# A change to a kernel

A Trainium2 kernel in raw Bass. Each change is traced through the code before it is run; then its result is given, and at the end why.

## The inputs

From the reference program:

~~~python
D_MODEL = 1024
BATCH = 1
SEQ = 1024
DEPTH = 2
CTX_LEN = 256
GRID_W = 64
HEAD_DIM = 64
MIX_W = D_MODEL
A_HEADS = D_MODEL // (4 * HEAD_DIM)
A_DK = HEAD_DIM // 2
A_DV = HEAD_DIM
A_W = A_HEADS * HEAD_DIM
B_HEADS = 3 * D_MODEL // (8 * HEAD_DIM)
B_KV_HEADS = 2
B_W = B_HEADS * HEAD_DIM
B_KV_W = B_KV_HEADS * HEAD_DIM
C_HEADS = 3 * D_MODEL // (8 * HEAD_DIM)
C_W = C_HEADS * HEAD_DIM
WIN_H = 8
WIN_W = 16
Q_BLOCK = 128
ROPE_THETA = 10000.0
EPS = 1e-6
SPLIT_SIZES = (A_W, A_W, A_W, A_W, B_W, B_KV_W, B_KV_W, B_W, C_W, C_W, C_W, C_W)
IN_W = sum(SPLIT_SIZES)
DEPTH_2 = 1
N_META = 16
CHUNK = 128
PAD = CHUNK - N_META
SB_HEADS = 4
SB_W = SB_HEADS * HEAD_DIM
SSD_HEADS = 8
SSD_W = SSD_HEADS * HEAD_DIM
SSD_GROUPS = 2
SSD_STATE = 128
SSD_CONV = 4
SSD_CONV_DIM = SSD_W + 2 * SSD_GROUPS * SSD_STATE
HG_HEADS = 4
HG_DK = 64
HG_DV = 64
HG_W = HG_HEADS * HG_DV
D_MIX = SB_W + SSD_W + HG_W
D_FF = 4 * D_MODEL
TINY = 1e-30
_first_inputs = second_inputs
def setup_inputs(seed=0):
    out = dict(first_inputs(seed))
    for name, value in second_inputs(seed + 1).items():
        if name != "x":
            out[name + "_2"] = value
    return out
def setup_inputs(seed=0):
    import zlib
    import numpy as np
    out = dict(_drawn_inputs(seed))
    spreads = {}
    factors = {'diff_q_norm': 4.653,
     'diff_k_norm': 4.048,
     'lambda_k1': 2.908,
     'lambda_q2': 5.432,
     'lambda_k2': 6.811,
     'gqa_q_norm': 8.0,
     'gqa_k_norm': 8.0,
     'nat_q_norm': 8.0,
     'nat_k_norm': 8.0,
     'nat_rpb': 8.0,
     'ssd_D_2': 30.229}
    for name, (base, spread) in spreads.items():
        noise = np.random.default_rng([zlib.crc32(name.encode()), seed]).standard_normal(out[name].shape)
        drawn = base * np.exp(spread * noise) if base else spread * noise
        out[name] = jnp.asarray(drawn.astype(out[name].dtype))
    for name, factor in factors.items():
        out[name] = (out[name] * factor).astype(out[name].dtype)
    return out
~~~

## The kernel

This version passes the check below. Parts that the changes do not touch are left out, as marked.

~~~python
import math
from contextlib import ExitStack
import concourse.bass as bass
from concourse import mybir
ALU = mybir.AluOpType
ACT = mybir.ActivationFunctionType
F32 = mybir.dt.float32
AX = mybir.AxisListType.X
P = 128
D = 1024
KC = D // P
SEQ, CTX = 1024, 256
XT, CT = SEQ // P, CTX // P
NT = XT + CT
LAYERS = 2
# ... lines 16 to 19 left out
BANK = 512
SLOTS = 2
HD = 64
WIDE = 128
AH, BH, BKV, CH = 4, 6, 2, 6
# ... lines 25 to 27 left out
B_ORDER = (0, 3, 1, 4, 2, 5)
A_Q, A_V, G_0, G_1, B_Q, B_V, C_Q, C_K, C_V = 0, 512, 768, 1280, 1792, 2304, 2432, 2816, 3200
L2T = XT + 1
S_Q, S_V, S_Z1, S_X, S_B, S_DT, H_Q, H_I = 0, 512, 1024, 1280, 1792, 2304, 2312, 2824
SBH, SSDH, SSDG, HGH = 4, 8, 2, 4
FF = 4096
LEVELS = 7
# ... lines 35 to 41 stand in the diff
        out[name] = (at, at + n)
        at += n
    return out, at
P1, N1 = places(C1)
P2, N2 = places(C2)
def by_columns(a):
    return a.reshape(GROWS, GRID // GCOLS, GCOLS, *a.shape[1:]).swapaxes(0, 1).reshape(a.shape)
# ... lines 49 to 63 left out
def constants():
# ... lines 65 to 79 left out
    rows = lane[:, None] % 32 == np.arange(2)[None, :]
    one = np.concatenate([eye, cosA, sinA, cosB, sinB, halves, np.ones((P, P)), rows], axis=1)
    j, t = np.arange(P)[:, None], np.arange(P)[None, :]
    levels, pairs = [], []
    for n in range(LEVELS):
        b = P >> (n + 1)
        mid = (t // (2 * b)) * 2 * b + b
        upper = t >= mid
# ... lines 88 to 94 stand in the diff
    return np.ascontiguousarray(one, np.float32), np.ascontiguousarray(two, np.float32)
class Signal:
    def __init__(self, nc, name):
        self.sem, self.base, self.sent = nc.alloc_semaphore(name), 0, 0
    def inc(self, n=1):
        self.sent += n
        return self.sem, n
# ... lines 102 to 113 left out
def spread(ap, shape, axis):
    return ap.unsqueeze(axis).to_broadcast(shape)
def chained(eng, signal):
    def step(ins):
        ins.then_inc(*signal.inc())
        eng.wait_ge(*signal(signal.sent))
    return step
class Program:
    def __init__(self, nc, io):
        self.nc, self.io, self.S = nc, io, Signals(nc)
        self.out_stored = nc.alloc_semaphore("out_stored")
        self.ring = nc.alloc_sbuf_tensor("ring", [P, SLOTS, KC * BANK], F32)
        self.ps = nc.alloc_psum_tensor("ps", [P, 8, BANK], F32)
# ... lines 127 to 133 left out
    def load(self, eng, i):
# ... lines 135 to 138 left out
        dst, at = self.view(i), 0
        pieces = self.chunks[i][0]
        for n, src in enumerate(pieces):
            w = src.shape[2]
            eng.dma_start(dst[:, :, at:at + w], src).then_inc(self.loaded[i % SLOTS], 16)
# ... lines 144 to 162 left out
    S = pr.S
# ... lines 164 to 184 left out
def stage_begin(pr, t, const_src, x_rows, loads, ada_src):
    nc, S, ps = pr.nc, pr.S, pr.ps
# ... lines 187 to 189 left out
    cols = ps[:, 6, 0:32].rearrange("p (b w) -> p b w", w=2)
    spans = [(0, 0, SEQ), (1, SEQ, SEQ + CTX)]
    with nc.Block() as block:
# ... lines 193 to 203 left out
        def _(pool):
# ... lines 205 to 207 left out
            pool.dma_start(t["const"], const_src).then_inc(*S["const_in"].inc(16))
        @block.scalar
        def _(act):
# ... lines 211 to 215 left out
            act.activation(cs[:, :, 0:2], t["cols"].rearrange("p (k w) -> p k w", w=2), ACT.Silu).then_inc(*S["cs_ready"].inc())
# ... lines 217 to 232 left out
        def _(dve):
# ... lines 234 to 244 left out
            dve.tensor_scalar(ssq[:, 0:NT], ssq[:, 0:NT], 1.0 / D, EPS, ALU.mult, ALU.add).then_inc(*S["v_ready"].inc())
# ... lines 246 to 272 left out
        def _(pe):
# ... lines 274 to 282 left out
            def rows(n):
# ... lines 284 to 307 left out
def stage_project(pr, hT, chunks, work):
    nc, S, ps = pr.nc, pr.S, pr.ps
# ... lines 310 to 317 left out
    sq, nrm, rot, tmp, st = work["sq"], work["nrm"], work["rot"], work["tmp"], work["st"]
    with nc.Block() as block:
# ... lines 320 to 323 left out
        def _(pe):
# ... lines 325 to 334 left out
            for n, (c, t) in enumerate(units):
# ... lines 336 to 341 left out
                last = t == chunks[c]["tiles"][-1]
# ... lines 343 to 356 left out
        def _(act):
# ... lines 358 to 369 left out
            for n, (c, t) in enumerate(units):
                ch = chunks[c]
# ... lines 372 to 397 left out
        def _(dve):
# ... lines 399 to 402 left out
            for m, (n, c, t) in enumerate(headed):
                ch = chunks[c]
# ... lines 405 to 416 left out
                dve.tensor_tensor(nrm[:, m % 2, 0:w].rearrange("p (h d) -> p h d", d=d),
                                  ps[:, n % 2, 0:w].rearrange("p (h d) -> p h d", d=d),
                                  spread(e, [P, nh, d], 2), ALU.mult).then_inc(*S["normed"].inc())
        @block.gpsimd
        def _(pool):
# ... lines 422 to 425 left out
            for m, (n, c, t) in enumerate(headed):
                ch = chunks[c]
# ... lines 428 to 456 left out
def stage_project_turned(pr, hT, YT, plan, work, ada=None, gate=None, raw=None, silu=(), sub=None, spare=None):
    nc, S, ps = pr.nc, pr.S, pr.ps
    i0 = pr.next_use
    flat = ps[:].rearrange("p b n -> p (b n)")
# ... lines 461 to 477 left out
    sq, nrm, rot, tmp, st = work["sq"], work["nrm"], work["rot"], work["tmp"], work["st"]
    jobs = len(ada["src"]) if ada else 0
    cols = ps[:, 7, 0:4 * jobs].rearrange("p (b w) -> p b w", w=2)
    spreads = gate["n"] if gate else 0
    spans = sub["spans"] if sub else []
    with nc.Block() as block:
# ... lines 484 to 503 left out
        def _(pe):
# ... lines 505 to 527 left out
            def transposes(m):
# ... lines 529 to 533 left out
                for b in range(b0, b1):
                    at = (b - b0) * P
# ... lines 536 to 572 left out
        def _(act):
# ... lines 574 to 590 left out
            def keep(m):
# ... lines 592 to 594 left out
                at = (2 + 2 * (m % 2)) * BANK
# ... lines 596 to 629 left out
        def _(dve):
# ... lines 631 to 655 left out
            for m, (n, spec, t) in enumerate(headed):
# ... lines 657 to 670 left out
                dve.tensor_tensor(nrm[:, m % 2, 0:w].rearrange("p (h d) -> p h d", d=d),
                                  ps[:, n % 2, 0:w].rearrange("p (h d) -> p h d", d=d),
                                  spread(e, [P, nh, d], 2), ALU.mult).then_inc(*S["normed"].inc())
# ... lines 674 to 687 left out
                dve.tensor_copy(gate["to"][:, w, h * BANK:(h + 1) * BANK], ps[:, 6 + i % 2, :]).then_inc(*S["gate_kept"].inc())
# ... lines 689 to 734 left out
def stage_diff(pr, tiles, qk, V, P1, P2, PT, OA, lam, w, ident, gates):
    nc, S, ps = pr.nc, pr.S, pr.ps
    i0 = pr.next_use
    flat = ps[:].rearrange("p b n -> p (b n)")
    st, rb, ro = w["st"], w["rb"], w["ro"]
# ... lines 740 to 745 left out
    R_AT, O_AT = ps[:, TB, 0:P], ps[:, TB, P:2 * P]
# ... lines 747 to 767 left out
    place = {use: j for j, use in enumerate(uses)}
# ... lines 769 to 775 left out
    with nc.Block() as block:
# ... lines 777 to 784 left out
        def _(pe):
            def scores(i):
                t, h = units[i]
                if i >= 1:
                    pe.wait_ge(*S["exps_0"](i))
                    pe.wait_ge(*S["exps_1"](i))
                parts = [(0, 0, BANK, 0), (1, BANK, BANK, BANK), (0, 2 * BANK, CTX, SEQ)] if t < XT else [(0, 0, CTX, SEQ)]
                for half, at, width, key in parts:
                    for m in range(2):
                        r = slice(64 * m + 32 * half, 64 * m + 32 * half + 32)
                        mm = pe.matmul(flat[:, 3 * m * BANK + at:3 * m * BANK + at + width], qk[r, h, t * P:(t + 1) * P],
                                       qk[r, AH + h, key:key + width], start=True, stop=True)
                        mm.then_inc(*S[f"scored_{m}"].inc())
# ... lines 798 to 805 left out
            def weighted(pair):
# ... lines 807 to 815 left out
                for b, key in enumerate(kt):
                    for e in range(2):
                        mm = pe.matmul(O_AT[64 * e:64 * e + 64, :], V[:, key, (h + e) * HD:(h + e + 1) * HD],
                                       PT[(2 * pair + e) % 4][:, b, :], start=(b == 0), stop=(b == len(kt) - 1))
                        if b == len(kt) - 1:
                            mm.then_inc(*S["o_ready"].inc())
# ... lines 822 to 850 left out
        def keep_group(eng, i, g):
            eng.wait_ge(*S["pT_ready"](sum(ng[:i]) + g + 1))
            if i >= 4:
                eng.wait_ge(*S["o_ready"](2 * ((i - 4) // 2) + 2))
# ... lines 855 to 861 left out
        def _(act):
# ... lines 863 to 871 left out
            def pair_outputs(pair):
                act.wait_ge(*S["r_ready"](pair + 1))
                act.wait_ge(*S["o_ready"](2 * pair + 2))
# ... lines 875 to 943 left out
def gated_outputs(pr, dve, pairs, YT, gated, o_at, r_at):
    S = pr.S
# ... lines 946 to 950 left out
    def outputs(p):
        dve.wait_ge(*S["o_ready"](2 * p + 2))
        dve.wait_ge(*S["r_used"](p + 1))
        dve.tensor_tensor(gate_of(p), o_at, gated[:, p % 2, :], ALU.mult).then_inc(*S["o_used"].inc())
    return gate_recips, outputs
def spread_recips(pr, pool, n, rb, st):
    S = pr.S
# ... lines 958 to 963 left out
def stage_grouped(pr, pairs, qk, V, YT, Pb, PT, w, ident):
    nc, S, ps = pr.nc, pr.S, pr.ps
    flat = ps[:].rearrange("p b n -> p (b n)")
    st, rb, gated = w["st"], w["rb"], w["gated"]
# ... lines 968 to 970 left out
    ALL = NT * P
    SHARED = slice(2 * BANK, 3 * BANK)
    XB, YB, ZB = 5, 6, 7
    O_AT, R_AT = ps[:, ZB, 0:P], ps[:, ZB, P:2 * P]
# ... lines 975 to 985 left out
    def scored_at(p, e):
        at = e * ALL if full[p] else 3 * e * BANK
        return flat[:, at:at + nk[p] * P]
    with nc.Block() as block:
        @block.tensor
        def _(pe):
            def scores(p):
                u = pairs[p]
                def score(e, at, width, key):
                    r = slice(64 * e, 64 * e + 64)
                    return pe.matmul(flat[:, at:at + width], qk[r, u["qb"], u["qt"] * P:(u["qt"] + 1) * P],
                                     qk[r, u["kb"], key:key + width], start=True, stop=True)
                if p:
                    pe.wait_ge(*S["exps"](2 * p))
                if not full[p]:
                    score(0, 0, CTX, SEQ).then_inc(*S["scored_0"].inc())
                    score(1, 3 * BANK, CTX, SEQ).then_inc(*S["scored_1"].inc())
                    return
                score(0, 0, BANK, 0)
                score(1, ALL, CTX, 0).then_inc(*S["shared_begun"].inc())
                score(1, 3 * BANK, BANK, CTX)
                score(0, BANK, BANK, BANK).then_inc(*S["scored_0"].inc())
                score(1, 4 * BANK, BANK, CTX + BANK).then_inc(*S["scored_1"].inc())
                pe.wait_ge(*S["shared_begun"](sum(full[:p + 1])))
                score(0, 2 * BANK, CTX, SEQ).then_inc(*S["scored_shared"].inc())
# ... lines 1011 to 1025 left out
            def weighted(p):
# ... lines 1027 to 1031 left out
                for b, key in enumerate(u["tiles"]):
                    for e in range(2):
                        mm = pe.matmul(O_AT[64 * e:64 * e + 64, :], V[:, key, u["v0"] + e * HD:u["v0"] + (e + 1) * HD],
                                       PT[:, p % 2, e * nk[p] + b, :], start=(b == 0), stop=(b == nk[p] - 1))
                        if b == nk[p] - 1:
                            mm.then_inc(*S["o_ready"].inc())
# ... lines 1038 to 1048 left out
        def keep_group(eng, j):
            p, half, bank, lo, by = groups[j]
            eng.wait_ge(*S["pT_ready"](j + 1))
            if p >= 2:
                eng.wait_ge(*S["o_ready"](2 * p - 2))
# ... lines 1054 to 1082 left out
        def _(dve):
            step = chained(dve, S["dve"])
            gate_recips, outputs = gated_outputs(pr, dve, pairs, YT, gated, O_AT, R_AT)
# ... lines 1086 to 1118 left out
def stage_window(pr, pairs, qk, V, YT, Pb, PT, w, ident, bias):
    nc, S, ps = pr.nc, pr.S, pr.ps
    flat = ps[:].rearrange("p b n -> p (b n)")
    st, rb, gated = w["st"], w["rb"], w["gated"]
# ... lines 1123 to 1126 left out
    O_AT, R_AT = ps[:, YB, 0:P], ps[:, XB, 2 * P:3 * P]
    def base(p):
        return p % 2 * 3 * BANK
    def scored_at(p, e):
        if not biased[p]:
            at = base(p) + 2 * e * BANK
        else:
            at = base(p) + (BANK + CTX if e else BANK - biased[p])
        return flat[:, at:at + nk[p] * P]
    def window_at(p, e):
        at = base(p) + (2 * BANK if e else BANK - biased[p])
# ... lines 1138 to 1147 left out
    with nc.Block() as block:
        @block.tensor
        def _(pe):
            def scores(p):
                u = pairs[p]
                def score(e, out, key):
                    r = slice(64 * e, 64 * e + 64)
                    return pe.matmul(out, qk[r, u["qb"], u["qt"] * P:(u["qt"] + 1) * P],
                                     qk[r, u["kb"], key:key + out.shape[1]], start=True, stop=True)
                if p >= 2:
                    pe.wait_ge(*S["exps"](2 * p - 2))
                if not biased[p]:
                    score(0, scored_at(p, 0), SEQ).then_inc(*S["scored_0"].inc())
                    score(1, scored_at(p, 1), SEQ).then_inc(*S["scored_1"].inc())
                    return
                at = base(p) + BANK
                score(1, flat[:, at + CTX:at + 2 * CTX], SEQ).then_inc(*S["shared_begun"].inc())
                score(0, window_at(p, 0), u["near"]).then_inc(*S["scored_0"].inc())
                score(1, window_at(p, 1), u["near"]).then_inc(*S["scored_1"].inc())
                pe.wait_ge(*S["shared_begun"](windows(p)))
                score(0, flat[:, at:at + CTX], SEQ).then_inc(*S["scored_shared"].inc())
# ... lines 1169 to 1199 left out
            def weighted(p):
# ... lines 1201 to 1208 left out
                for b in range(nk[p]):
                    for e in range(2):
                        mm = pe.matmul(O_AT[64 * e:64 * e + 64, :], V[:, u["tiles"][e][b], u["v0"] + e * HD:u["v0"] + (e + 1) * HD],
                                       PT[:, p % 2, e * nk[p] + b, :], start=(b == 0), stop=(b == nk[p] - 1))
                        if b == nk[p] - 1:
                            mm.then_inc(*S["o_ready"].inc())
# ... lines 1215 to 1226 left out
        def keep_group(eng, p, g):
            lo, hi = sizes(p)[g]
            if p >= 2:
                eng.wait_ge(*S["o_ready"](2 * p - 2))
# ... lines 1231 to 1258 left out
        def _(dve):
            step = chained(dve, S["dve"])
            gate_recips, outputs = gated_outputs(pr, dve, pairs, YT, gated, O_AT, R_AT)
# ... lines 1262 to 1273 left out
            def maximum_shared(p):
# ... lines 1275 to 1278 left out
                at = base(p) + BANK
# ... lines 1280 to 1321 left out
def stage_out_turned(pr, tiles, YT, x_rows, dst_rows, gate, xt, res, nx, loads, parameters=None, lead=None):
    nc, S, ps = pr.nc, pr.S, pr.ps
# ... lines 1324 to 1326 left out
    with nc.Block() as block:
# ... lines 1328 to 1340 left out
        def _(pool):
            for dst, src in loads:
                pool.dma_start(dst, src).then_inc(*S["loads_in"].inc(16))
            if lead:
                rows, src, x = lead
                pool.memset(x, 0.0).then_inc(*S["lead_zero"].inc())
                pool.wait_ge(*S["lead_zero"](1))
                pool.dma_start(x[rows, :], src).then_inc(*S["lead_in"].inc(16))
# ... lines 1349 to 1416 left out
def norm_scale_dve(pr, dve, step, nx, q, x):
    S = pr.S
    v, e, tmp = (nx["st"][:, q % 2, i:i + 1] for i in range(3))
    dve.wait_ge(*S["x_squared"](q + 1))
    dve.tensor_scalar(v, v, 1.0 / D, EPS, ALU.mult, ALU.add).then_inc(*S["nv_ready"].inc())
# ... lines 1422 to 1426 left out
    S = pr.S
# ... lines 1428 to 1437 left out
        ins = dve.tensor_scalar(nx["put"](q, k), nx["shape"](q, pr.ps[:, 6, k * P:(k + 1) * P]), nx["scale"](q, k), nx["shift"](q, k),
                                ALU.mult, ALU.add)
# ... lines 1440 to 1443 left out
        ins = act.activation(nx["put"](q, k), nx["shape"](q, pr.ps[:, 7, (k - 4) * P:(k - 3) * P]), ACT.Identity,
                             scale=nx["scale"](q, k), bias=nx["shift"](q, k))
    ins.then_inc(*pr.S["nT_put_act"].inc())
def stage_out(pr, tiles, Y, yT, x_rows, dst_rows, xt, res, ident, hn, nx):
    nc, S, ps = pr.nc, pr.S, pr.ps
    i0 = pr.next_use
    n = len(tiles)
    OH, gain, sq, st = hn["hg"], hn["gain"], hn["sq"], hn["st"]
# ... lines 1452 to 1575 left out
def stage_mlp(pr, hT, hid, mix, x_rows, out_rows, out_sem):
    nc, S, ps = pr.nc, pr.S, pr.ps
# ... lines 1578 to 1581 left out
    steps, chunk = [], 0
    for half in range(2):
# ... lines 1584 to 1610 left out
    def tokens(half):
        at = half * BANK
# ... lines 1613 to 1615 left out
    with nc.Block() as block:
# ... lines 1617 to 1620 left out
        def _(pe):
            for q, (kind, half, pair, j, c) in enumerate(steps):
# ... lines 1623 to 1625 left out
                if kind == "up":
                    A, B, T, M = up_weights(c, j), tokens(half), Hc, Wu[:, n % 2]
# ... lines 1628 to 1645 left out
                else:
                    A, B, T, M = hidden(j, pair), down_weights(c, j), Wd[:, n % 2], Hd[:, n % 2]
# ... lines 1648 to 1691 left out
        def _(pool):
            for q, (kind, half, pair, j, c) in enumerate(steps):
                n = nth[q]
                if kind == "down":
                    B, T = down_weights(c, j), Wd[:, n % 2]
# ... lines 1697 to 1702 left out
        def _(dve):
            step = chained(dve, S["dve"])
            def mix_tokens(half):
                B, T = tokens(half), Hc
# ... lines 1707 to 1712 left out
            def mix(q):
# ... lines 1714 to 1726 left out
                else:
                    A, B, T, M = hidden(j, pair), down_weights(c, j), Wd[:, n % 2], Hd[:, n % 2]
# ... lines 1729 to 1794 left out
def stage_stick_conv(pr, qk, V, Y, c, buf, hT, convT, raw, cw, cb):
    nc, S, ps = pr.nc, pr.S, pr.ps
    i0 = pr.next_use
    steps = [(qt, kt) for qt in range(1, L2T) for kt in range(qt, -1, -1)]
# ... lines 1799 to 1808 left out
    def tap_steps():
        at, i = {}, 1
# ... lines 1811 to 1831 left out
    with nc.Block() as block:
# ... lines 1833 to 1836 left out
        def _(pe):
# ... lines 1838 to 1857 left out
            def scores(i):
                qt, kt = steps[i]
                if i >= 2:
                    pe.wait_ge(*S["minus_log_sig"](i - 1))
                for half in range(2):
                    for b in range(2):
                        r = slice(64 * half, 64 * half + 64)
                        mm = pe.matmul(ps[:, 2 * (i % 2) + half, b * P:(b + 1) * P], qk[r, 2 + b, kt * P:(kt + 1) * P],
                                       qk[r, b, qt * P:(qt + 1) * P], start=True, stop=True)
                mm.then_inc(*S["scored"].inc())
# ... lines 1868 to 1879 left out
            def weighted(i):
# ... lines 1881 to 1886 left out
                for h in range(SBH):
                    at = (h % 2) * 2 * P + (h // 2) * P
# ... lines 1889 to 1908 left out
        more = [sum(1 for x in steps[:i] if x[0] != x[1]) for i in range(n + 1)]
# ... lines 1910 to 1914 left out
        def _(act):
# ... lines 1916 to 1918 left out
            def tails(i):
                act.wait_ge(*S["scored"](i + 1))
# ... lines 1921 to 2016 left out
def stage_ssd(pr, hT, convT, Vh, Y, dt, par, c, b_):
    nc, S, ps = pr.nc, pr.S, pr.ps
    i0 = pr.next_use
    H, NH = SSDH, L2T * SSDH
    aU, xt, Bt, W, xdt, xend, st, cbm, E, t1, t2 = (b_[k] for k in ("aU", "xt", "Bt", "W", "xdt", "xend", "state", "cbm", "E",
                                                                   "t1", "t2"))
# ... lines 2023 to 2033 left out
    with nc.Block() as block:
# ... lines 2035 to 2038 left out
        def _(act):
# ... lines 2040 to 2049 left out
            flat = dt[:].rearrange("p t h -> p (t h)")
# ... lines 2051 to 2092 left out
        def _(dve):
            step = chained(dve, S["dve"])
            flat = dt[:].rearrange("p t h -> p (t h)")
            dve.tensor_tensor(dt[:], dt[:], spread(dtb, [P, L2T, H], 1), ALU.add).then_inc(*S["dt_biased"].inc())
            dve.memset(xdt[:, H * HD:], 0.0)
            dve.memset(st[:], 0.0).then_inc(*S["state_zero"].inc())
# ... lines 2099 to 2106 left out
            for i in range(L2T):
# ... lines 2108 to 2127 left out
                if i < L2T - 1:
                    if i >= 1:
                        dve.wait_ge(*S["off_done"](i))
                    else:
                        dve.wait_ge(*S["state_zero"](1))
# ... lines 2133 to 2146 left out
        def _(pe):
# ... lines 2148 to 2169 left out
            for i in range(L2T):
                ch = slice(i * P, (i + 1) * P)
# ... lines 2172 to 2224 left out
def stage_hg_project(pr, hT, qk, Kt, LF, c, work):
    nc, S, ps = pr.nc, pr.S, pr.ps
# ... lines 2227 to 2295 left out
                    ins = dve.tensor_scalar(LF[:, t, :], LF[:, t, :], c["valid"], None, ALU.mult)
                ins.then_inc(*S["f_used"].inc())
                dve.wait_ge(*S["k_exp"](t + 1))
                if t == 0:
                    step(dve.tensor_scalar(Kt[:, t, :], Kt[:, t, :], c["valid"], None, ALU.mult))
                dve.tensor_copy(rot[:, t % 2, W:2 * W], Kt[:, t, :]).then_inc(*S["k_ready"].inc())
# ... lines 2302 to 2310 stand in the diff
            def sums(i, fb):
                if 2 * i + fb >= 1:
                    pe.wait_ge(*S["decayed"](2 * i + fb))
                for q in range(3):
                    mm = pe.matmul(ps[:, q, 0:TW], LF[:, i, fb * P:(fb + 1) * P], c["levels"][:, q * TW:(q + 1) * TW],
                                   start=True, stop=True)
                mm.then_inc(*S["sums"].inc())
            def end_sums(i):
                if i >= 1:
                    pe.wait_ge(*S["state_new"](i))
                    pe.wait_ge(*S["decayed"](2 * i + 2))
                for fb in range(2):
                    mm = pe.matmul(ps[:, fb, TW:BANK], c["gt"], LF[:, i, fb * P:(fb + 1) * P], start=True, stop=True)
                mm.then_inc(*S["end_sums"].inc())
# ... lines 2325 to 2385 stand in the diff
            decay(0, 1)
            for i in range(n):
                act.wait_ge(*S["end_sums"](i + 1))
                if i >= 1:
                    act.wait_ge(*S["kend_ready"](i))
                act.activation(EE[:].rearrange("p (b n) -> p b n", b=2), ps[:, 0:2, TW:BANK], ACT.Exp)\
                   .then_inc(*S["end_decayed"].inc())
                if i + 1 < n:
                    decay(i + 1, 0)
                    decay(i + 1, 1)
        @block.gpsimd
        def _(pool):
            for i in range(n):
                if i >= 1:
                    pool.wait_ge(*S["state_sum"](i))
                pool.wait_ge(*S["end_decayed"](i + 1))
                pool.tensor_tensor(kend[:], EE[:], Kt[:, i, :], ALU.mult).then_inc(*S["kend_ready"].inc())
                if i + 1 < n:
                    nx, ch = i + 1, slice((i + 1) * P, (i + 2) * P)
                    if i >= 2:
# ... lines 2406 to 2428 stand in the diff
            q_levels(0, 1)
            for i in range(n):
                for h in range(HGH):
                    if i >= 1:
                        j = (i - 1) * HGH + h
# ... lines 2434 to 2456 stand in the diff
INPUTS = {"x": (SEQ, D), "ctx": (CTX, D), "cols": (P, 2 * KC), "w_ada": (LAYERS, D, 3 * D), "w_in": (LAYERS, D, 3584),
          "w_out": (LAYERS, D, D), "small": (LAYERS, P, 576), "mods": (P, LAYERS * 32), "rpb": (LAYERS, P, CH * RPB_W), "subln": (P, LAYERS),
          "meta": (16, D), "w_in2": (D, 3336), "w_out2": (D, D), "w_up": (D, FF), "w_down": (FF, D), "small2": (P, 1232),
          "const1": (P, N1), "const2": (P, N2)}
def by_k(w):
    return w.rearrange("(k p) n -> p k n", p=P)
def plan_weights(io):
    chunks = []
    def add(w, *pieces):
        chunks.append(([by_k(w)[:, :, a:b] for a, b in pieces], KC, sum(b - a for a, b in pieces)))
# ... lines 2467 to 2481 left out
    for half in range(2):
# ... lines 2483 to 2488 left out
def layer(pr, l, io, T, const, x_src, ctx_src, dst, nx, loads, lead=None):
    nc, S = pr.nc, pr.S
    hT, YT, small, mod = (T[k] for k in ("hT", "YT", "small", "mod"))
    last = l == LAYERS - 1
# ... lines 2493 to 2504 left out
    def project(name, blocks, v_width, plan, rot_width, roped, **more):
        s = ExitStack()
        qk = s.enter_context(nc.sbuf_tensor(f"qk_{name}_{l}", [P, blocks, NT * P], F32))
        V = s.enter_context(nc.sbuf_tensor(f"v_{name}_{l}", [P, NT, v_width], F32))
        with ExitStack() as w:
            sb = lambda nm, shape: w.enter_context(nc.sbuf_tensor(f"{nm}_{name}_{l}", shape, F32))
# ... lines 2511 to 2514 left out
    def small_work(w, name):
        sb = lambda nm, shape: w.enter_context(nc.sbuf_tensor(f"{nm}_{name}_{l}", shape, F32))
        return {"st": sb("stat", [P, 4, 10]), "rb": sb("rb", [P, 2, P]), "gated": sb("gated", [P, 2, P])}
    only_k_a = lambda t: (8, 16) if last and t >= XT else (0, 16)
    s, qk, V = project("a", 8, AH * HD, lambda qk, V: {
# ... lines 2520 to 2524 left out
    with s, ExitStack() as w:
        sb = lambda nm, shape: w.enter_context(nc.sbuf_tensor(f"{nm}_a_{l}", shape, F32))
# ... lines 2527 to 2529 left out
        with ExitStack() as v:
            three = v.enter_context(nc.sbuf_tensor(f"PT_a_{l}", [P, 3, NT, P], F32))
            PT = [three[:, 0], three[:, 1], three[:, 2], later[:, 5 * NT * P:6 * NT * P].rearrange("p (b n) -> p b n", b=NT)]
            work = {"st": v.enter_context(nc.sbuf_tensor(f"stat_a_{l}", [P, 4, 8], F32)),
                    "rb": v.enter_context(nc.sbuf_tensor(f"rb_a_{l}", [P, 2, P], F32)),
                    "ro": v.enter_context(nc.sbuf_tensor(f"ro_a_{l}", [P, 2, 2 * P], F32))}
# ... lines 2536 to 2554 left out
    s, qk, V = project("b", 4, BKV * HD, lambda qk, V: {
# ... lines 2556 to 2562 left out
    with s, ExitStack() as w:
        sb = lambda nm, shape: w.enter_context(nc.sbuf_tensor(f"{nm}_b_{l}", shape, F32))
        Pb, PT = sb("P", [P, 2, 2, NT * P]), sb("PT", [P, 2, 2 * NT, P])
        pairs = [{"qt": t, "qb": hp, "kb": 3, "v0": 0, "yk": 2 + hp, "tiles": every if t < XT else every[XT:]}
# ... lines 2567 to 2578 left out
    s, qk, V = project("c", 6, CH * HD, lambda qk, V: {
# ... lines 2580 to 2584 left out
    with s, ExitStack() as w:
        sb = lambda nm, shape: w.enter_context(nc.sbuf_tensor(f"{nm}_c_{l}", shape, F32))
        def bias(dve, u, e):
            dve.wait_ge(*S[f"bias_in_{u['qb']}"](0))
            at = 384 if u["qt"] == 0 else 640 if u["qt"] == XT - 1 else 0
# ... lines 2590 to 2596 left out
        Pb, PT = sb("P", [P, 2, 2, 5 * P]), sb("PT", [P, 2, 10, P])
        pairs = [window(hp, t) for hp in range(3) for t in queries[XT:] + queries[0:XT]]
        stage_window(pr, pairs, qk, V, YT, Pb, PT, small_work(w, "c"), ident, bias)
    with outer, ExitStack() as w:
        sb = lambda nm, shape: w.enter_context(nc.sbuf_tensor(f"{nm}_{l}", shape, F32))
        nx = {**nx, "xn": sb("xn", [P, 2, D]), "st": sb("nst", [P, 2, 4]), "ident": ident}
        stage_out_turned(pr, queries, YT, lambda t: x_src(t) if t < XT else ctx_src(t - XT), dst, lambda t: gate[:, t // XT, :],
                         sb("xt", [P, 2, D]), sb("res", [P, 2, D]), nx, loads, parameters=None if last else T,
                         lead=(*lead, sb("lead", [P, D])[:]) if lead else None)
def build(nc, io, out):
    pr = Program(nc, io)
    pr.chunks = plan_weights(io)
    x1 = nc.dram_tensor("x1", (NT * P, D), F32, kind="Internal").ap()
    x2 = nc.dram_tensor("x2", (SEQ, D), F32, kind="Internal").ap()
    x3 = nc.dram_tensor("x3", (SEQ, D), F32, kind="Internal").ap()
    def rows(ap):
# ... lines 2613 to 2619 stand in the diff
    io["spill"] = nc.dram_tensor("gates", (P, KC, NT * P), F32, kind="Internal").ap()
    c = {k: consts[:, a:b] for k, (a, b) in P2.items()}
    L2 = L2T * P
    hT2 = hT_all[:, 0:KC * L2].rearrange("p (k n) -> p k n", k=KC)
    h2T = hT_all[:, 0:KC * SEQ].rearrange("p (k n) -> p k n", k=KC)
    same = lambda q, ap: ap
    with ExitStack() as s:
        sb = lambda name, *shape: s.enter_context(nc.sbuf_tensor(name, list(shape), F32))
        T = {"hT": hT, "YT": sb("YT", P, KC, NT * P), "small": small, "lam": sb("lam", P, 8), "lamj": sb("lamj", P, 2, DIFF_D),
             "mod": sb("mod", P, LAYERS, 24, 2), "mods": sb("mods", P, LAYERS, 32), "cs": sb("cs", P, KC, 32),
             "raw": consts[:, N1:N1 + 2 * BANK].rearrange("p (a n) -> p a n", a=2), "cols": sb("cols", P, 2 * KC)[:], "subln": sb("subln", P, LAYERS),
             "gains": small[:, 128:576].rearrange("p (g d) -> p g d", d=HD)}
# ... lines 2632 to 2656 left out
    with whole, ExitStack() as s:
        sb = lambda name, *shape: s.enter_context(nc.sbuf_tensor(name, list(shape), F32))
        with ExitStack() as m:
# ... lines 2660 to 2663 left out
            V = sm("V2", P, L2T, SBH * HD + WIDE - HD)
            with nc.sbuf_tensor("convT", [P, 8, L2T * P], F32) as convT:
                with nc.sbuf_tensor("qk_sb", [P, 4, L2T * P], F32) as qk:
# ... lines 2667 to 2685 left out
                with ExitStack() as w:
                    sw = lambda nm, *shape: w.enter_context(nc.sbuf_tensor(f"{nm}_ssd", list(shape), F32))
                    NH = L2T * SSDH
                    stage_ssd(pr, hT, convT, V, Y, dt, small[:, 1208:1240], c, {
                        "aU": sw("aU", P, 2, SSDH, P), "xt": sw("xt", P, 2, BANK), "Bt": sw("Bt", P, 2, 2 * P),
                        "W": sw("W", P, SSDH, P), "xdt": sw("xdt", P, BANK + WIDE - HD), "xend": sw("xend", P, BANK), "state": sw("state", P, BANK),
                        "cbm": sw("cbm", P, 2, P), "E": sw("E", P, 3, NH), "t1": sw("t1", P, BANK), "t2": sw("t2", P, BANK),
                        "sc": sw("sc", P, 3, NH)})
            OH = sm("O_hg", P, XT, 256)
            with ExitStack() as w:
                sw = lambda nm, *shape: w.enter_context(nc.sbuf_tensor(f"{nm}_hg", list(shape), F32))
# ... lines 2697 to 2709 stand in the diff
                          c["ident"], {"hg": OH, "gain": small[:, 144:1168], "sq": sw("sq", P, 2, D), "st": sw("hst", P, 2, 3, 10)}, {
                    "put": lambda q, k: h2T[:, k, q * P:(q + 1) * P], "shape": same, "scale": lambda q, k: small[:, 8 + k:9 + k],
                    "shift": lambda q, k: 0.0, "xn": sw("xn", P, 2, D), "st": sw("nst", P, 2, 4), "ident": c["ident"]})
        hid = sb("hid", P, FF // P, BANK)
        tail = hT_all[:, KC * SEQ:KC * SEQ + 3 * BANK]
        stage_mlp(pr, h2T, hid, {
            "tokens": sb("Hc", P, 4, 4, BANK // 2), "up": sb("Wu", P, 2, 4, 4, P), "down": sb("Wd", P, 2, 4, BANK),
            "hidden": consts[:, 2 * D:2 * D + 8 * P].rearrange("p (b x n) -> p b x n", b=2, x=4),
            "sums": tail.rearrange("p (x n) -> p x n", x=3), "x": consts[:, 0:2 * D].rearrange("p (t n) -> p t n", t=2)},
            rows(x3), rows(out), pr.out_stored)
def kernel(**inputs):
# ... lines 2721 to 2726 left out
    cols = lambda v: v.reshape(-1, P).T
    wide = lambda v: _np.concatenate([v, _np.zeros(HD - v.size, v.dtype)])
    small = [_np.concatenate([tall(a[n][l]) for n in ("lambda_q1", "lambda_k1", "lambda_q2", "lambda_k2")]
# ... lines 2730 to 2766 left out
~~~

## The check

Each version is built for the chip and then run in the instruction-level simulator with its race detector on. The run must end, and the outputs must be finite and agree with the reference within bounds. A version can fail by a data race, a semaphore race, a deadlock, NaN or inf, wrong values, a read of memory that it has not written, or a refusal by the build. The simulator fills memory that was never written with NaN and refuses most reads of bytes that still belong to an earlier tile.

## Change 1, to the kernel above

~~~diff
--- before.py
+++ after.py
@@ -35,7 +35,7 @@
 ROPE_A, ROPE_B = XT * DIFF_D, XT * HD
 C1 = {"ident": P, "cosA": ROPE_A, "sinA": ROPE_A, "cosB": ROPE_B, "sinB": ROPE_B, "halves": P, "one": P, "rows": 2}
 C2 = {"ident": P, "le": P, "gt": P, "one": P, "lt": P, "ngt": P, "none": P, "valid": 1, "levels": (LEVELS + 2) * P,
-      "pairs": (LEVELS + 1) * P}
+      "pairs": LEVELS * P}
 def places(sizes):
     at, out = 0, {}
     for name, n in sizes.items():
@@ -88,7 +88,7 @@
         levels.append(np.where(upper, (j >= mid) & (j <= t), (j > t) & (j < mid)))
         pairs.append((j // (2 * b) == t // (2 * b)) & (j % (2 * b) < b) & (t % (2 * b) >= b))
     levels += [j <= t, j > t]
-    pairs.append(j == t)
+    pairs = [pairs[0] | pairs[1], *pairs[2:], j == t]
     valid = (np.arange(P) >= P - 16)[:, None]
     two = np.concatenate([eye, j <= t, j > t, np.ones((P, P)), j < t, -(1.0 * (j > t)), -np.ones((P, P)), valid]
                          + levels + pairs, axis=1)
@@ -2302,9 +2302,10 @@
     pr.end(1)
 def stage_hg(pr, qk, Kt, LF, Vh, OH, c, b_):
     nc, S, ps = pr.nc, pr.S, pr.ps
-    EX, Qt, Kl, Qg, EE, kend, Sm, st, dec = (b_[k] for k in ("EX", "Qt", "Kl", "Qg", "EE", "kend", "Sm", "state", "decay"))
+    EX, Qt, Kl, EE, kend, Sm, st, dec = (b_[k] for k in ("EX", "Qt", "Kl", "EE", "kend", "Sm", "state", "decay"))
     TW = 3 * P
     n = L2T
+    place = lambda m, fb: 2 * m + fb + 1
     with nc.Block() as block:
         @block.tensor
         def _(pe):
@@ -2325,61 +2326,71 @@
             def scores(i, fb):
                 ch = slice(i * P, (i + 1) * P)
                 j = (i - 1) * HGH + 2 * fb
+                pe.wait_ge(*S["q_levels"](place(i, fb)))
+                pe.wait_ge(*S["k_levels"](place(i - 1, fb)))
                 if j >= 2:
                     pe.wait_ge(*S["masked"](j))
-                for v in range(LEVELS + 1):
+                def score(e, rows, cols, at, k_, q_):
+                    out = ps[rows, 4 + 2 * e + at // 4, at % 4 * P + cols.start:at % 4 * P + cols.stop]
+                    return pe.matmul(out, k_, q_, start=True, stop=True)
+                low, high, all_ = slice(0, P // 2), slice(P // 2, P), slice(0, P)
+                for v in (1, 0, *range(2, LEVELS + 1)):
                     for e in range(2):
                         r = slice(64 * e, 64 * e + 64)
-                        k_, q_ = (Kl[r, i % 2, fb, v, :], Qt[r, i % 2, fb, v, :]) if v < LEVELS else (qk[r, 2 + fb, ch], qk[r, fb, ch])
-                        mm = pe.matmul(ps[:, 4 + 2 * e + v // 4, (v % 4) * P:(v % 4 + 1) * P], k_, q_, start=True, stop=True)
-                        if v == LEVELS:
-                            mm.then_inc(*S["scored"].inc())
+                        if v == 0:
+                            score(e, low, high, 0, Kl[r, i % 2, fb, 0, low], Qt[r, i % 2, fb, 0, high])
+                        elif v < LEVELS:
+                            score(e, all_, all_, v - 1, Kl[r, i % 2, fb, v, :], Qt[r, i % 2, fb, v, :])
+                        else:
+                            score(e, all_, all_, v - 1, qk[r, 2 + fb, ch], qk[r, fb, ch]).then_inc(*S["scored"].inc())
+            def outputs(i, h):
+                fb, r = h // 2, slice(64 * (h % 2), 64 * (h % 2) + 64)
+                j = (i - 1) * HGH + h
+                pe.wait_ge(*S["masked"](j + 1))
+                pe.matmul(ps[:, 3, h * P:h * P + WIDE], Sm[:, h % 2, :], Vh[:, i, h * HD:h * HD + WIDE],
+                          start=True, stop=False, skip_group_check=True)
+                if j >= 1:
+                    pe.wait_ge(*S["o_ready"](j))
+                pe.matmul(ps[:, 3, h * P:h * P + HD], Qt[r, i % 2, fb, LEVELS, :], st[r, fb, :], start=False, stop=True,
+                          skip_group_check=True).then_inc(*S["o_ready"].inc())
             sums(0, 0)
             sums(0, 1)
             for i in range(n):
                 if i >= 1:
-                    pe.wait_ge(*S["q_levels"](i + 1))
-                    pe.wait_ge(*S["k_levels"](i))
                     scores(i, 0)
                 else:
                     pe.wait_ge(*S["decayed"](2))
                 end_sums(i)
+                if i + 1 < n:
+                    pe.wait_ge(*S["end_decayed"](i + 1))
+                    sums(i + 1, 0)
                 if i >= 2:
                     pe.wait_ge(*S["o_used"](i - 1))
-                for h in range(HGH):
-                    if i >= 1:
-                        fb, r = h // 2, slice(64 * (h % 2), 64 * (h % 2) + 64)
-                        j = (i - 1) * HGH + h
-                        pe.wait_ge(*S["masked"](j + 1))
-                        o = ps[:, 3, h * P:h * P + HD]
-                        for v in range(LEVELS + 1):
-                            pe.matmul(ps[:, 3, h * P:h * P + WIDE], Sm[:, h % 2, v, :], Vh[:, i, h * HD:h * HD + WIDE],
-                                      start=(v == 0), stop=(v == LEVELS), skip_group_check=True)
-                        if j >= 1:
-                            pe.wait_ge(*S["o_ready"](j))
-                        pe.matmul(o, Qg[r, i % 2, fb, :], st[r, fb, :], start=False, stop=True, skip_group_check=True)\
-                          .then_inc(*S["o_ready"].inc())
-                    if i >= 1 and h == 0:
-                        scores(i, 1)
-                    if h < 2 and i + 1 < n:
-                        if h == 0:
-                            pe.wait_ge(*S["end_decayed"](i + 1))
-                        sums(i + 1, h)
+                if i >= 1:
+                    outputs(i, 0)
+                    scores(i, 1)
+                if i + 1 < n:
+                    sums(i + 1, 1)
+                if i >= 1:
+                    for h in range(1, HGH):
+                        outputs(i, h)
                 pe.wait_ge(*S["kend_ready"](i + 1))
                 if i + 1 < n:
                     pe.wait_ge(*S["decayed"](2 * i + 4))
                 for fb in range(2):
-                    mm = pe.matmul(ps[:, fb, TW:BANK], kend[:, fb * P:(fb + 1) * P], Vh[:, i, fb * P:(fb + 1) * P],
-                                   start=True, stop=True)
+                    for half in range(2):
+                        at = fb * P + 64 * half
+                        mm = pe.matmul(ps[64 * half:64 * half + 64, fb, TW:TW + HD], kend[:, at:at + 64], Vh[:, i, at:at + HD],
+                                       start=True, stop=True)
                 mm.then_inc(*S["state_sum"].inc())
         @block.scalar
         def _(act):
             def decay(i, fb):
                 act.wait_ge(*S["sums"](2 * i + fb + 1))
-                if fb == 0 and i >= 1:
-                    act.wait_ge(*S["q_levels"](i))
-                    if i >= 2:
-                        act.wait_ge(*S["k_levels"](i - 1))
+                if i >= 1:
+                    act.wait_ge(*S["q_levels"](place(i - 1, fb)))
+                if i >= 2:
+                    act.wait_ge(*S["k_levels"](place(i - 2, fb)))
                 act.activation(EX[:, fb, :, :].rearrange("p v n -> p (v n)").rearrange("p (a n) -> p a n", a=3),
                                ps[:, 0:3, 0:TW], ACT.Exp).then_inc(*S["decayed"].inc())
             decay(0, 0)
@@ -2406,23 +2417,22 @@
                         pool.wait_ge(*S["scored"](HGH * (i - 1)))
                     for fb in range(2):
                         pool.wait_ge(*S["decayed"](2 * nx + fb + 1))
-                        ins = pool.tensor_tensor(Kl[:, nx % 2, fb, :, :], EX[:, fb, 0:LEVELS, :],
-                                                 spread(qk[:, 2 + fb, ch], [P, LEVELS, P], 1), ALU.mult)
-                    ins.then_inc(*S["k_levels"].inc())
+                        pool.tensor_tensor(Kl[:, nx % 2, fb, :, :], EX[:, fb, 0:LEVELS, :],
+                                           spread(qk[:, 2 + fb, ch], [P, LEVELS, P], 1), ALU.mult).then_inc(*S["k_levels"].inc())
         @block.vector
         def _(dve):
+            flat = ps[:].rearrange("p b n -> p (b n)")
+            masks = c["pairs"].bitcast(mybir.dt.int32).rearrange("p (v n) -> p v n", v=LEVELS)
             def q_levels(i, fb):
                 ch = slice(i * P, (i + 1) * P)
                 dve.wait_ge(*S["decayed"](2 * i + fb + 1))
                 if i >= 1:
                     if i >= 3:
                         dve.wait_ge(*S["o_ready"](HGH * (i - 2)))
-                    dve.tensor_tensor(Qt[:, i % 2, fb, :, :], EX[:, fb, 0:LEVELS, :], spread(qk[:, fb, ch], [P, LEVELS, P], 1),
-                                      ALU.mult)
-                    dve.tensor_tensor(Qg[:, i % 2, fb, :], EX[:, fb, LEVELS, :], qk[:, fb, ch], ALU.mult)
-                ins = dve.tensor_copy(dec[:, i % 2, fb:fb + 1], EX[:, fb, LEVELS, P - 1:P])
-                if fb == 1:
-                    ins.then_inc(*S["q_levels"].inc())
+                    dve.tensor_tensor(Qt[:, i % 2, fb, :, :], EX[:, fb, 0:LEVELS + 1, :],
+                                      spread(qk[:, fb, ch], [P, LEVELS + 1, P], 1), ALU.mult)
+                dve.tensor_copy(dec[:, i % 2, fb:fb + 1], EX[:, fb, LEVELS, P - 1:P]).then_inc(*S["q_levels"].inc())
+            dve.memset(Sm[:], 0.0)
             dve.memset(st[:], 0.0).then_inc(*S["state_zero"].inc())
             dve.wait_ge(*S["state_zero"](1))
             q_levels(0, 0)
@@ -2434,23 +2444,21 @@
                         dve.wait_ge(*S["scored"](j + 1))
                         if j >= 2:
                             dve.wait_ge(*S["o_ready"](j - 1))
-                        dve.tensor_tensor(Sm[:, h % 2, :, :].rearrange("p v n -> p (v n)").rearrange("p (a n) -> p a n", a=2),
-                                          ps[:, 4 + 2 * (h % 2):6 + 2 * (h % 2), :],
-                                          c["pairs"].rearrange("p (a n) -> p a n", a=2), ALU.mult).then_inc(*S["masked"].inc())
+                        at = (4 + 2 * (h % 2)) * BANK
+                        dve.copy_predicated(spread(Sm[:, h % 2, :], [P, LEVELS, P], 1), masks,
+                                            flat[:, at:at + LEVELS * P].rearrange("p (v n) -> p v n", v=LEVELS))\
+                           .then_inc(*S["masked"].inc())
                     if h % 2 == 1 and i + 1 < n:
                         q_levels(i + 1, h // 2)
                 if i >= 1:
                     dve.wait_ge(*S["o_ready"](HGH * i))
                     dve.tensor_copy(OH[:, i - 1, :].rearrange("p (h d) -> p h d", h=HGH),
                                     ps[:, 3, :].rearrange("p (h d) -> p h d", h=HGH)[:, :, 0:HD]).then_inc(*S["o_used"].inc())
-                dve.wait_ge(*S["q_levels"](i + 1))
+                dve.wait_ge(*S["q_levels"](place(i, 1)))
                 dve.wait_ge(*S["state_sum"](i + 1))
                 for fb in range(2):
-                    for half in range(2):
-                        r = slice(64 * half, 64 * half + 64)
-                        ins = dve.scalar_tensor_tensor(out=st[r, fb, :], in0=st[r, fb, :], scalar=dec[r, i % 2, fb:fb + 1],
-                                                       in1=ps[r, fb, TW + 64 * half:TW + 64 * half + 64],
-                                                       op0=ALU.mult, op1=ALU.add)
+                    ins = dve.scalar_tensor_tensor(out=st[:, fb, :], in0=st[:, fb, :], scalar=dec[:, i % 2, fb:fb + 1],
+                                                   in1=ps[:, fb, TW:TW + HD], op0=ALU.mult, op1=ALU.add)
                 ins.then_inc(*S["state_new"].inc())
                 dve.wait_ge(*S["state_new"](i + 1))
     pr.end()
@@ -2613,7 +2621,7 @@
         return lambda t: ap[t * P:(t + 1) * P, :]
     whole = ExitStack()
     sb = lambda name, *shape: whole.enter_context(nc.sbuf_tensor(name, list(shape), F32))
-    consts, small = sb("const", P, max(N1, N2)), sb("small", P, 1240)
+    consts, small = sb("const", P, 2 * D + 8 * P), sb("small", P, 1240)
     hT_all = sb("hT", P, KC * NT * P)
     hT = hT_all[:].rearrange("p (k n) -> p k n", k=KC)
     const = {k: consts[:, a:b] for k, (a, b) in P1.items()}
@@ -2697,13 +2705,15 @@
                 qk, Kt, LF = sw("qk", P, 4, L2T * P), sw("K", P, L2T, 256), sw("LF", P, L2T, 256)
                 with nc.sbuf_tensor("rot_hg", [P, 2, BANK], F32) as rot, nc.sbuf_tensor("sg_hg", [P, 2, 3, 256], F32) as sg:
                     stage_hg_project(pr, hT, qk, Kt, LF, c, {"rot": rot, "sg": sg})
-                room = hT_all[:, 0:8 * LEVELS * P].rearrange("p (a f v n) -> p a f v n", a=4, f=2, v=LEVELS)
+                QL, KL = 4 * (LEVELS + 1) * P, 4 * LEVELS * P
+                Qt = hT_all[:, 0:QL].rearrange("p (a f v n) -> p a f v n", a=2, f=2, v=LEVELS + 1)
+                Kl = hT_all[:, QL:QL + KL].rearrange("p (a f v n) -> p a f v n", a=2, f=2, v=LEVELS)
                 with ExitStack() as v:
                     sv = lambda nm, *shape: v.enter_context(nc.sbuf_tensor(f"{nm}_hgc", list(shape), F32))
                     stage_hg(pr, qk, Kt, LF, V, OH, c, {
-                        "EX": sv("EX", P, 2, LEVELS + 2, P), "Qt": room[:, 0:2], "Kl": room[:, 2:4],
-                        "Qg": sv("Qg", P, 2, 2, P), "decay": sv("decay", P, 2, 2), "EE": sv("EE", P, 256), "kend": sv("kend", P, 256),
-                        "Sm": sv("Sm", P, 2, LEVELS + 1, P), "state": sv("state", P, 2, HD)})
+                        "EX": sv("EX", P, 2, LEVELS + 2, P), "Qt": Qt, "Kl": Kl,
+                        "decay": sv("decay", P, 2, 2), "EE": sv("EE", P, 256), "kend": sv("kend", P, 256),
+                        "Sm": sv("Sm", P, 2, P), "state": sv("state", P, 2, HD)})
             with ExitStack() as w:
                 sw = lambda nm, *shape: w.enter_context(nc.sbuf_tensor(f"{nm}_o2", list(shape), F32))
                 stage_out(pr, list(range(XT)), Y, sw("yT", P, 2, KC, P), rows(x2), rows(x3), sw("xt", P, 2, D), sw("res", P, 2, D),
~~~

### Trace

1. Hunks in diff order.
 - `C2["pairs"]` shrinks from 8·128 to 7·128 columns, and `constants` merges `pairs[0] | pairs[1]`.
 - `stage_hg` drops `Qg` and adds `place`.
 - PE: `scores` packs 7 slots in banks 4-7, with level 0 as a 64×64 piece. `outputs` does one Sm matmul per head in bank 3. `sums(i + 1, ...)` moves. State sums become 64-row pieces in banks 0 and 1.
 - ACT `decay` waits per `fb`. Pool increments `k_levels` per `fb`.
 - DVE: `Qt` gains slot 7, `q_levels` is counted per `fb`, `Sm` is zeroed and then filled by `copy_predicated`, and the state update spans all 128 partitions.
 - `consts` is 3072 wide, and `Qt` and `Kl` are carved out of `hT_all`.

2. Mask sizes. The seven old level masks and the diagonal become [p0|p1, p2..p6, eye], which is 1+5+1 = 7 blocks or 896 columns, equal to `LEVELS * P`. N2 = 7·128 + 1 + 9·128 + 896 = 2945, against 3073 before. N1 = 128+256+256+512+512+128+128+2 = 1922, so the view `consts[:, N1:N1+2*BANK]` ends at 2946. `hidden` in the MLP ends at 2048+1024 = 3072. All of these fit in 3072. The DMA that fills const2 is in left-out lines; if it named the whole tensor its shape would no longer match N2. That cannot be decided here.

3. Does each score slot hold the product that its mask selects? `v=1` writes all 128×128 of slot 0. Then `v=0` writes partitions 0-63, columns 64-127 of slot 0, with `Kl[r, ..., 0, low]` (64 columns, so M=64) against `Qt[..., 0, high]`. Level 0 has b=64, so its mask is j<64, t≥64: exactly that quarter. Level 1's mask stays inside 64-blocks, so the quarter it loses is unused. The second `start=True` clears bits and not data, as the Trainium skill's PSUM page says, and nothing accumulates there. `v=2..7` go to slots 1..6, matching p2..p6 and eye.

4. Could those two writes to slot 0 be reordered, or collide across row tiles? For one `e` both use rows 64e..64e+63, and the TensorE page has MATMULs start and complete in program order. The other `e` uses banks 6 and 7 instead of 4 and 5. No score bank is shared by two row tiles.

5. `copy_predicated`. The mask is 1.0f or 0.0f seen as int32, so nonzero exactly where true. The mask is in SBUF and the data in PSUM: one PSUM tensor input, with starts in quadrant 0. The data spans columns 0..895 of banks 4-5 or 6-7, every column written by a full-size matmul. The output has step 0 over seven slots, so each Sm element is named seven times. Is one of these writes lost? The seven masks are disjoint and their union is j≤t, so each such element has exactly one true predicate. If false predicates write nothing, the result is the sum the old multiply and eight matmuls formed. If the instruction instead wrote back old contents for false lanes, a later slot would undo an earlier one. The Trainium skill does not say; the name and the design both point to masked writes. This remains the chief doubt.

6. First contents of Sm: `dve.memset(Sm[:], 0.0)` precedes the st memset whose `state_zero` DVE waits on, and the VectorE queue is strict FIFO. Elements j>t stay zero for all trips; elements j≤t are rewritten each time. Reuse of slot h%2 waits `o_ready(j - 1)`, which covers head j-2, and `masked(j + 1)` precedes each PE read.

7. Counts of `q_levels`. DVE runs (0,0),(0,1), then in trip i (i+1,0) after h=1 and (i+1,1) after h=3, giving 1,2,3,4...; `place(1,1)` = 4 agrees. `k_levels` runs nx=1 fb 0,1 → 1,2; `scores(1,1)` waits `place(0,1)` = 2, which agrees. `decay(2,0)` needs the readers of EX[0] for trip 1: q at place(1,0)=3 and k at place(0,0)=1; both are waited on. `decay(1,fb)` needs q only, since Pool makes no Kl for trip 0.

8. Cycle check, i=1. PE: scores(1,0), end_sums(1) after `state_new(1)` and `decayed(4)`, `end_decayed(2)`, sums(2,0) after `decayed(4)`, outputs(1,0) after `masked(1)`, scores(1,1) after `masked(2)`, sums(2,1) after `decayed(5)`. DVE masks h=0 and h=1 from `scored` 1 and 2, then q_levels(2,0) waits `decayed(5)`, which ACT gives from sums(2,0), already issued. DVE h=2 waits `scored(3)` and `o_ready(1)`; h=3 waits `o_ready(2)`, from outputs(1,1), which needs `masked(2)` and `o_ready(1)`. q_levels(2,1) waits `decayed(6)`, from sums(2,1), which precedes outputs(1,1). PE then waits `kend_ready(2)` and `decayed(6)`. No cycle closes.
 - For i=0, sums(1,1) waits `decayed(3)`, which ACT reaches after q_levels count 1.
 - For i=8 no sums remain, and `kend_ready(9)` follows the EE read.

9. Banks 0-2 and the moved sums. sums(i+1,0) comes after `end_decayed(i+1)`, so ACT has left banks 0 and 1, and DVE's state read of the previous trip was closed by `state_new(i)` in end_sums. The state sums wait `decayed(2i+4)`, so ACT's reads of both sums are over. No collision is open.

10. State pieces. `at = fb*P + 64*half` pairs kend and V of head 2fb+half and writes partitions 64·half.., columns 384..447. Both halves are written before DVE reads `ps[:, fb, TW:TW + HD]`; the increment is on the last of four in-order matmuls. The halves lie in different quadrants, so neither `start` clears the other's bits. `st[:, fb, :]` and `dec[:, i%2, fb]` hold the same heads by partition as before.

11. Output accumulation. Sm matmul with `start=True` sets bits on 128 columns of bank 3, and the `st` matmul adds in the first 64. A next head's `start` clears bits of finished heads only. V's last slice ends at 192+128 = 320, its width. `Qt[..., LEVELS, :]` is EX slot 7 times q, formerly Qg. Its reuse at trip i+2 waits `o_ready(HGH*(i-2))` inside q_levels: q_levels(3) waits 4, all of trip 1. Kl reuse waits `scored(4*(i-1))`, equally sufficient.

12. Space: QL+KL = 4096+3584 = 7680 of 10240 columns in `hT_all`; the new tiles shrink, so SBUF falls.

13. Weighing: no race, cycle or unwritten read was found. The riskiest access is the step-0 predicated write into Sm; disjoint masks from `pairs = [pairs[0] | pairs[1], *pairs[2:], j == t]` close it as far as the print goes, and wrong values would be the alternative. The forecast is a pass.

Verdict before the run: it passes the check (chance of passing: 77 in 100).

### Result

The version was refused by the build.

~~~text
AssertionError: CopyPredicated output 0 (Sm_hgc): the access pattern [[256, 128], [0, 7], [1, 128]] ([step, count] pairs, steps in elements) names some elements more than once. No semaphore wait can go between two writes of one instruction, and bass does not define which of them stays (an accumulating DMA loses additions). Name each element once, or split the instruction into several, each waiting for the one before to complete.
  line 2774, in kernel: build(nc, io, out)
  line 2713, in build: stage_hg(pr, qk, Kt, LF, V, OH, c, {
  line 2422, in stage_hg: @block.vector
  line 2448, in _: dve.copy_predicated(spread(Sm[:, h % 2, :], [P, LEVELS, P], 1), masks,
~~~

## Trying a fix

The build refuses output 0 of the `CopyPredicated` on `Sm_hgc`. In the pattern, [256, 128] walks the partitions of a tile with 2·128 columns, [0, 7] is the axis that `spread(Sm[:, h % 2, :], [P, LEVELS, P], 1)` adds, and [1, 128] is one row. Each element is therefore named seven times. The change's `dve.copy_predicated` line set this off; the old multiply gave every level its own block of `Sm`. Step 5 counted the seven namings but let the disjoint masks excuse them, although the rule judges the pattern and no wait fits inside one instruction. A repair that keeps one block of `Sm` per head needs seven outputs without repetition, ordered by six completions, and can keep one `masked` increment per head at the end. Restoring the blocks would undo the merged output matmul. No other printed output of the change repeats elements.

~~~diff
--- before.py
+++ after.py
@@ -2424,4 +2424,5 @@
             flat = ps[:].rearrange("p b n -> p (b n)")
             masks = c["pairs"].bitcast(mybir.dt.int32).rearrange("p (v n) -> p v n", v=LEVELS)
+            step = chained(dve, S["dve"])
             def q_levels(i, fb):
                 ch = slice(i * P, (i + 1) * P)
@@ -2446,7 +2447,9 @@
                             dve.wait_ge(*S["o_ready"](j - 1))
                         at = (4 + 2 * (h % 2)) * BANK
-                        dve.copy_predicated(spread(Sm[:, h % 2, :], [P, LEVELS, P], 1), masks,
-                                            flat[:, at:at + LEVELS * P].rearrange("p (v n) -> p v n", v=LEVELS))\
-                           .then_inc(*S["masked"].inc())
+                        for v in range(LEVELS):
+                            ins = dve.copy_predicated(Sm[:, h % 2, :], masks[:, v, :], flat[:, at + v * P:at + (v + 1) * P])
+                            if v < LEVELS - 1:
+                                step(ins)
+                        ins.then_inc(*S["masked"].inc())
                     if h % 2 == 1 and i + 1 < n:
                         q_levels(i + 1, h // 2)
~~~

Each copy now names 128 distinct columns, and `step` makes the next one wait, so the last copy's `masked` increment implies all seven. The count stays one per head, and the added waits depend only on VectorE's own earlier copies, so no cycle appears. Masks and scores keep their slot pairing. The remaining risk is what the refusal hid: the narrower `consts`, the partial score write, or the left-out const2 load. The local fault is closed, so a pass is likely. Chance of passing: 82 in 100.

The patched version passed the check.

The run confirms that seven copies per head, six awaited on `S["dve"]` and the last incrementing `masked`, pass the check; the patched version was not run on a chip. The patch cures the fault. It keeps the merged output matmul and the one-block `Sm`, and gives up the single copy instruction per head. The pass also means that the narrower `consts`, the partial score write and the const2 load, in part a guess at left-out lines, brought no failure.

## Why change 1 failed

The rule comes from the build's message: an output operand may name each element once, because no wait fits between two writes of one instruction. It is judged on the access pattern, so mask values play no part. Before the change the multiply wrote `Sm[:, h % 2, :, :]`, which had a block for each of the `LEVELS + 1` slots, and the PE added the blocks in PSUM.

On a chip. The build refuses this version, so no program exists and nothing reaches a chip.

The trace in hindsight. Step 5 met the deciding place and closed it wrongly. It saw the repeat in the output, then argued from disjoint masks about which value would stay, as if predicate values decided whether the operand is legal. `spread(Sm[:, h % 2, :], [P, LEVELS, P], 1)` in the output position shows the repeat by itself; elsewhere in the diff `spread` stands on inputs. The Trainium skill's DMA page warns of the same repeat for a DMA's destination, while allowing a source to repeat, which was a hint to ask the question of this output too. Step 13 ranked this access as the riskiest, but offered only wrong values as the alternative to a pass.

The patched version applies the seven masks one after another to the same columns, and its outputs agree with the reference, so in the simulator an element with a false predicate keeps its value. The run does not decide step 5's doubt whether such an element is left unwritten or written back with its old contents, since each copy waits for the one before and both would give the same result. Step 6 holds as well: the `Sm` memset still carries no increment of its own, and the wait on the later `st` memset was enough for the check.

To carry over. When the output pattern of an instruction names an element more than once, as a broadcast with a step-0 dim does, treat the repeat itself as the fault. Disjoint predicates do not make such an output legal for this builder.
